# A change to a kernel

A Trainium2 kernel in Tile for eight cores. Each change is traced through the code before it is run; then its result is given, and at the end why.

## The inputs

From the reference program:

~~~python
D_MODEL = 1024
BATCH = 1
SEQ = 512
DEPTH = 2
GRID_W = 64
CTX_LEN = 256
HG_WIDTH = D_MODEL // 2
HG_HEADS = HG_WIDTH // 128
HG_DK = HG_WIDTH // HG_HEADS
HG_DV = HG_DK
ML_WIDTH = D_MODEL - HG_WIDTH
ML_HEADS = 4
ML_DK = ML_WIDTH // ML_HEADS // 2
ML_DV = ML_WIDTH // ML_HEADS
ML_CONV = 3
MIX_WIDTH = HG_WIDTH + ML_WIDTH
PROJ_DIM = 5 * HG_WIDTH + 2 * ML_HEADS * ML_DK + 2 * ML_WIDTH + 4 * ML_HEADS
CHUNK = 64
D_FF = 2816
N_EXPERTS = 8
TOP_K = 2
D_EXPERT = D_FF // TOP_K
DEEPNORM_ALPHA = (2 * DEPTH) ** 0.25
DEEPNORM_BETA = (8 * DEPTH) ** -0.25
LN_EPS = 1e-5
RMS_EPS = 1e-6
kernel_name = "hgrn2_mlstm_hybrid_dit_moe"
_drawn_inputs = setup_float32
def setup_float32(seed: int = 0) -> dict:
    key = jax.random.key(0)
    ks = jax.random.split(key, 24)
    nrm = jax.random.normal
    f32 = jnp.float32
    n_dense = (DEPTH + 1) // 2
    n_moe = DEPTH // 2
    d_in = D_MODEL ** -0.5
    ig_b = 0.1 * nrm(ks[10], (DEPTH, 2, 1, ML_HEADS), f32)
    fg_b = jnp.linspace(3.0, 6.0, ML_HEADS, dtype=f32) + 0.1 * nrm(ks[11], (DEPTH, 2, 1, ML_HEADS), f32)
    return {
        "x": nrm(ks[0], (BATCH, SEQ, D_MODEL), f32),
        "c": nrm(ks[1], (BATCH, D_MODEL), f32),
        "ctx": nrm(ks[2], (BATCH, CTX_LEN, D_MODEL), f32),
        "c_ctx": nrm(ks[3], (D_MODEL,), f32),
        "w_ada": 0.5 * d_in * nrm(ks[4], (DEPTH, D_MODEL, 6 * D_MODEL), f32),
        "b_ada": 0.02 * nrm(ks[5], (DEPTH, 6 * D_MODEL), f32),
        "w_in": d_in * nrm(ks[6], (DEPTH, D_MODEL, PROJ_DIM), f32),
        "ml_conv_w": (ML_CONV ** -0.5) * nrm(ks[7], (DEPTH, ML_CONV, 2 * ML_HEADS * ML_DK), f32),
        "ml_conv_b": 0.02 * nrm(ks[8], (DEPTH, 2 * ML_HEADS * ML_DK), f32),
        "hg_lower_bound": 0.1 * nrm(ks[9], (DEPTH, 2, HG_WIDTH), f32),
        "ml_gate_bias": jnp.concatenate([ig_b, fg_b], axis=2),
        "hg_norm": 1.0 + 0.05 * nrm(ks[12], (DEPTH, HG_HEADS, HG_DV), f32),
        "ml_norm": 1.0 + 0.05 * nrm(ks[13], (DEPTH, ML_HEADS, ML_DV), f32),
        "w_out": DEEPNORM_BETA * (MIX_WIDTH ** -0.5) * nrm(ks[14], (DEPTH, MIX_WIDTH, D_MODEL), f32),
        "ln_g": 1.0 + 0.05 * nrm(ks[15], (DEPTH, 2, D_MODEL), f32),
        "ln_b": 0.02 * nrm(ks[16], (DEPTH, 2, D_MODEL), f32),
        "ffn_w_gate_up": d_in * nrm(ks[17], (n_dense, D_MODEL, 2 * D_FF), f32),
        "ffn_w_down": DEEPNORM_BETA * (D_FF ** -0.5) * nrm(ks[18], (n_dense, D_FF, D_MODEL), f32),
        "router_w": d_in * nrm(ks[19], (n_moe, D_MODEL, N_EXPERTS), f32),
        "router_b": 0.01 * nrm(ks[20], (n_moe, N_EXPERTS), f32),
        "moe_w_gate_up": d_in * nrm(ks[21], (n_moe, N_EXPERTS, D_MODEL, 2 * D_EXPERT), f32),
        "moe_w_down": DEEPNORM_BETA * (D_EXPERT ** -0.5) * nrm(ks[22], (n_moe, N_EXPERTS, D_EXPERT, D_MODEL), f32),
    }
def setup_float32(seed=0):
    import zlib
    import numpy as np
    out = dict(_drawn_inputs(seed))
    spreads = {}
    factors = {'ctx': 6.237,
     'c_ctx': 4.363,
     'b_ada': 4.366,
     'ml_conv_b': 8.0,
     'hg_lower_bound': 23.779,
     'hg_norm': 8.0,
     'ml_norm': 8.0,
     'router_b': 47.431}
    for name, (base, spread) in spreads.items():
        noise = np.random.default_rng([zlib.crc32(name.encode()), seed]).standard_normal(out[name].shape)
        drawn = base * np.exp(spread * noise) if base else spread * noise
        out[name] = __import__('jax').numpy.asarray(drawn.astype(out[name].dtype))
    for name, factor in factors.items():
        out[name] = (out[name] * factor).astype(out[name].dtype)
    return out
def setup_inputs():
    return {k: jnp.asarray(v).astype(jnp.bfloat16) for k, v in setup_float32(0).items()}
~~~

## The kernel

This version passes the check below. Parts that the changes do not touch are left out, as marked.

~~~python
import contextlib
import ml_dtypes
import numpy as np
import concourse.bass as bass
import concourse.tile as tile
from concourse import mybir
F32 = mybir.dt.float32
BF = mybir.dt.bfloat16
U8 = mybir.dt.uint8
ALU = mybir.AluOpType
AF = mybir.ActivationFunctionType
RG = [list(range(8))]
ALPHA = 4.0 ** 0.25
LN_EPS = 1e-5
RMS_EPS = 1e-6
T = 768
LN32 = float(np.log(32.0))
MASKED = (1, 2, 4, 8)
SCAN = (
    """
ms K K2 f F pp:1 O z q c:0 qu:1 qk:1 ku:2 proj:2:0 w:0 l0:0 l0:1 qu:2 mg:0 ku:3
proj:2:1:0 qk:2 w:1 cv:0
lm:1 proj:2:1:1 qu:3 w:2 mg:1 ku:4
lm:2 p:0 qk:3 qu:4 mg:2 cm:0 v:0 cv:1 ku:5 O2:0
lm:3 p:5 c:1 qk:4 qu:5 mg:3 v:1 cs:0 vc:0 cm:1 ku:6 O2:1
lm:4 p:1 qk:5 qu:6 c:4 mg:4 v:2 vc:1 cs:1 ku:7
# ... lines 27 to 33 stand in the diff
proj:2:1:0 qk:2 w:1 cv:0
lm:1 proj:2:1:1 qu:3 w:2 mg:1 ku:4
lm:2 p:0 qk:3 qu:4 mg:2 cm:0 v:0 cv:1 ku:5
lm:3 p:5 c:1 qk:4 qu:5 mg:3 v:1 cs:0 vc:0 cm:1 ku:6
lm:4 p:1 qk:5 qu:6 c:4 mg:4 v:2 vc:1 cs:1 ku:7
# ... lines 39 to 45 stand in the diff
    mybir.EngineType.PE,
    mybir.EngineType.Activation,
    mybir.EngineType.DVE,
    mybir.EngineType.Pool,
    mybir.EngineType.SP,
}
DIRECT = (16, 32, 64)
def input_shard_spec():
    return {
        "w_ada": (None, None, ("core_a", "core_b", "hbm")),
        "b_ada": (None, ("core_a", "core_b", "hbm")),
        "hg_lower_bound": (None, "hbm", ("core_a", "core_b")),
        "ml_gate_bias": (None, "hbm", None, ("core_a", "core_b")),
        "moe_w_gate_up": (None, ("core_a", "core_b", "hbm"), None, None),
        "moe_w_down": (None, ("core_a", "core_b", "hbm"), None, None),
    }
def _consts(nc):
    eye = np.eye(128, dtype=np.float32)
    own = np.zeros((128, 128), np.float32)
    part = 0
    for nts in ((0, 1), (2, 3, 4, 5)):
        for ab in range(2):
            for nt in nts:
                for q in range(8):
                    own[part, 16 * nt + 8 * ab + (7 - q if ab else q)] = 1.0
# ... lines 71 to 108 left out
def kernel(tc, ins, outs):
# ... lines 110 to 119 left out
    with es:
        P1 = es.enter_context(tc.tile_pool(name="consts", bufs=1))
        W = es.enter_context(tc.tile_pool(name="weights", bufs=1))
        FW = es.enter_context(tc.tile_pool(name="ffnw", bufs=7))
# ... lines 124 to 129 left out
        V, S, G, TE, SP = nc.vector, nc.scalar, nc.gpsimd, nc.tensor, nc.sync
        def mm(out, lhsT, rhs, start, stop, **kw):
            TE.matmul(out=out, lhsT=lhsT, rhs=rhs, start=start, stop=stop, **kw)
        def gate(dst, src):
            G.tensor_copy(dst, src)
# ... lines 135 to 137 left out
        def busy(n, w, p=None):
            p = lv("busy") if p is None else p
            for _ in range(n):
# ... lines 141 to 145 left out
        def chunk(name):
            return FW.tile([128, 6144], BF, name=name, tag="ch")
        vrA = P1.tile([28, 128], BF, name="vrA")
        SP.dma_start(out=vrA[8:16, :], in_=ins["c_ctx"][:].rearrange("(k p) -> k p", p=128))
        S.dma_start(out=vrA[0:8, :], in_=ins["c"][0].rearrange("(k p) -> k p", p=128))
        fx = P1.tile([128, 2, 128], BF, name="fx")
        SP.dma_start(out=fx[:], in_=c_fixed[:, :, :])
        S.dma_start(out=vrA[16:28, :], in_=ins["b_ada"][:, :].rearrange("l (k p) -> (l k) p", p=128))
        wada = [chunk("wada0")]
        wsrc = ins["w_ada"][0].rearrange("(k p) n -> p k n", p=128)
        wdst = wada[0][:].rearrange("p (k n) -> p k n", k=8)
        SP.dma_start(out=wdst, in_=wsrc)
        xt = A.tile([128, 6, 1024], BF, name="xt", tag="xt")
        SP.dma_start(out=xt[:, 0:2, :], in_=ins["ctx"][0].rearrange("(t p) f -> p t f", p=128))
        SP.dma_start(out=xt[:, 2:6, :], in_=ins["x"][0].rearrange("(t p) f -> p t f", p=128))
# ... lines 161 to 179 left out
        def load_a(l, after=None):
            w = ins["w_in"][l].rearrange("(k p) n -> p k n", p=128)
            wA = W.tile([128, 8, 3, 128], BF, name=f"wA{l}", tag="wA")
            wV = W.tile([128, 8, 258], BF, name=f"wV{l}", tag="wV")
            gate(wA[0:1, 0, 0, 0:1], after)
            SP.dma_start(out=wA[:, :, 0, :], in_=w[:, :, bass.ds(512 + 512 * d + 128 * h, 128)])
            return wA, wV
        def load_b(l, wA, wV, after=None):
            w = ins["w_in"][l].rearrange("(k p) n -> p k n", p=128)
            if after is not None:
                gate(wA[0:1, 0, 1, 0:1], after)
            SP.dma_start(out=wA[:, :, 1, :], in_=w[:, :, bass.ds(128 * h, 128)])
            for g in range(2):
                SP.dma_start(
                    out=wV[:, :, 256 + g : 257 + g],
                    in_=w[:, :, bass.ds(3584 + 8 * d + h + 4 * g, 1)],
                    allow_slow_non_contiguous=True,
                )
            SP.dma_start(out=wA[:, :, 2, 0:64], in_=w[:, :, bass.ds(2560 + 64 * h, 64)])
            SP.dma_start(out=wA[:, :, 2, 64:128], in_=w[:, :, bass.ds(2816 + 64 * h, 64)])
            SP.dma_start(out=wV[:, :, 0:128], in_=w[:, :, bass.ds(1536 + 128 * h, 128)])
            SP.dma_start(out=wV[:, :, 128:256], in_=w[:, :, bass.ds(3072 + 128 * h, 128)])
        def load_g(l, after=None):
            w = ins["w_in"][l].rearrange("(k p) n -> p k n", p=128)
            wG = W.tile([128, 8, 2, 512], BF, name=f"wG{l}", tag="wG")
            if after is not None:
                gate(wG[0:1, 0, 0, 0:1], after)
            SP.dma_start(out=wG[:, :, 0, :], in_=w[:, :, 2048:2560])
# ... lines 208 to 217 stand in the diff
        def load_ffn(c, after=None):
            ch = chunk("ffc")
            if after is not None:
                gate(ch[0:1, 0:1], after)
            gu = ch[:, 0:4096].rearrange("p (k g n) -> p k g n", k=8, g=2)
            wd = ch[:, 4096:6144].rearrange("p (k n) -> p k n", k=2)
            SP.dma_start(out=gu[:, :, 0, :], in_=fsrc[:, :, 256 * c : 256 * c + 256])
            SP.dma_start(out=gu[:, :, 1, :], in_=fsrc[:, :, 2816 + 256 * c : 3072 + 256 * c])
            SP.dma_start(out=wd, in_=dsrc[:, 2 * c : 2 * c + 2, :])
            return gu, wd
        onesf = P1.tile([128, 128], F32, name="onesf")
        G.memset(onesf[:], 1.0)
        epsc = P1.tile([128, 2], F32, name="epsc")
        V.memset(epsc[:, 0:1], LN_EPS)
        V.memset(epsc[:, 1:2], RMS_EPS)
        def warm(func, src):
            dm = A.tile([1, 1], F32, name="dm", tag="dm", bufs=4)
            S.activation(dm[:], src, func, bias=epsc[0:1, 0:1], scale=0.0)
        warm(AF.Tanh, epsc[0:1, 0:1])
        vcA = P1.tile([128, 28], F32, name="vcA")
        pva = ps("pva")
        mm(pva[:, 0:28], vrA[:], idb[0:28, 0:28], True, True)
        V.tensor_copy(vcA[:], pva[:, 0:28])
        sg = P1.tile([128, 16], F32, name="sg")
        S.activation(sg[:], pva[:, 0:16], AF.Tanh, scale=0.5)
# ... lines 243 to 274 left out
        with tc.collective(replica_groups=RG, shared_outs=[malls[0][:]], sems=1) as cc:
            (recv,) = cc.sems
            inc = cc.remote_dma_broadcast_einops(malls[0][:], mrow0[:], remote_sem=recv, repeat="R p f -> S p R f")
            lwa = load_a(0, mrow0[0:1, 0:1])
            cc.wait_inc(recv, inc, acquire=[malls[0][:]])
        cf = P1.tile([128, 385], F32, name="cf")
        G.dma_start(out=cf[:], in_=c_f32[:, :])
        idf, upper, negm = cf[:, 0:128], cf[:, 128:256], cf[:, 256:384]
        mk = P1.tile([128, 6, 128], U8, name="mk")
        G.dma_start(out=mk[:], in_=c_mask[:, :, :])
        load_b(0, *lwa, malls[0][0:1, 0, 0:1])
        xo = A.tile([96, 1024], BF, name="xo", tag="xo")
        row = 0
        for name, nt in (("ctx", 2), ("x", 4)):
            for off in (8 * pid, (7 - pid) * 8 + 64):
                G.dma_start(
                    out=xo[row : row + 8 * nt, :],
                    in_=ins[name][0].rearrange("(t r) f -> t r f", t=nt)[:, bass.ds(off, 8), :],
                )
                row += 8 * nt
        wG = load_g(0)
        selt = P1.tile([128, 8], F32, name="selt")
        rb = P1.tile([128, 8], BF, name="rb")
        rw = P1.tile([128, 8, 8], BF, name="rw")
        wada.append(chunk("wada1"))
        SP.dma_start(
            out=wada[1][:].rearrange("p (k n) -> p k n", k=8), in_=ins["w_ada"][1].rearrange("(k p) n -> p k n", p=128)
        )
# ... lines 303 to 308 stand in the diff
        def mbc(l, c, m, k0, k1, n):
            return modc[l][:, c, 8 * m + k0 : 8 * m + k1].unsqueeze(2).to_broadcast([128, k1 - k0, n])
        hT = A.tile([128, 8, T], BF, name="hT", tag="hT")
        mods_recv(0)
        gbf = P1.tile([128, 2, 2], F32, name="gbf")
        vc = P1.tile([128, 90], F32, name="vc")
        rwf = P1.tile([128, 8, 8], F32, name="rwf")
        upb = P1.tile([128, 128], BF, name="upb")
        oml1 = P1.tile([128, 1], F32, name="oml1")
        kfc = P1.tile([128, 2, 4], F32, name="kfc")
        for x, v in enumerate((-0.25, 0.25, 0.5, 0.5)):
            V.memset(kfc[:, 0, x : x + 1], v)
        hnorm = P1.tile([128, 16], F32, name="hnorm")
        tapc = P1.tile([128, 2, 3], F32, name="tapc")
        tapt = P1.tile([128, 2, 3], F32, name="tapt")
        def column_consts():
            pvc = lv("pvc")
            mm(pvc[:, 0:90], vrB[:], idb[0:90, 0:90], True, True)
            V.tensor_copy(vc[:], pvc[:, 0:90])
            V.tensor_copy(gbf[:], gb[:])
            V.tensor_sub(oml1[:], vc[:, 80:81], vc[:, 81:82])
        def tap_consts():
            for l in range(2):
                c0, c2 = vc[:, 82 + 3 * l : 83 + 3 * l], vc[:, 84 + 3 * l : 85 + 3 * l]
                for o, x, y in ((0, c0, c2), (2, c2, c0)):
                    G.tensor_scalar_mul(tapc[:, l, o : o + 1], x, ds2[:, 0:1])
                    G.tensor_scalar(tapt[:, l, o : o + 1], y, ds2[:, 1:2], tapc[:, l, o : o + 1], ALU.mult, ALU.add)
                G.tensor_copy(tapt[:, l, 1:2], vc[:, 83 + 3 * l : 84 + 3 * l])
            G.tensor_sub(su6[:], upper[0:6, 0:6], idf[0:6, 0:6])
        su6 = P1.tile([6, 6], F32, name="su6")
        def late_consts():
# ... lines 340 to 345 left out
            G.tensor_scalar_mul(hnorm[:], vc[:, 64:80], 0.5)
# ... lines 347 to 349 left out
        def own_tokens():
            for half in range(2):
                pxo = ps("pxo")
                for k in range(4):
                    mm(pxo[:, 96 * k : 96 * k + 96], xo[:, 512 * half + 128 * k : 512 * half + 128 * k + 128], ownp[0:96, 0:96], True, True)
                V.tensor_copy(xrt[:, 4 * half : 4 * half + 4, :], pxo[:, 0:384].rearrange("p (k t) -> p k t", k=4))
# ... lines 356 to 365 left out
        def lncol(l, i):
            o = (l * 2 + i) * 8
            return vc[:, o : o + 8], vc[:, 32 + o : 40 + o]
# ... lines 369 to 380 left out
        def layer_norm(xr, pv, l, m, i, nctx, ntok):
# ... lines 382 to 385 left out
            for half in range(2):
                k0, k1 = 4 * half, 4 * half + 4
                if nctx:
                    V.tensor_tensor(u[:, k0:k1, 0:nctx], pv[half][:, :, 0:nctx], mbc(l, 1, m, k0, k1, nctx), ALU.mult)
                V.tensor_tensor(
                    u[:, k0:k1, nctx:ntok], pv[half][:, :, nctx:ntok], mbc(l, 0, m, k0, k1, ntok - nctx), ALU.mult
# ... lines 392 to 396 left out
            for half in range(2):
                for c, src in ((0, ub), (1, us)):
                    for k in range(4 * half, 4 * half + 4):
                        mm(
                            pst[:, 128 * c : 128 * c + ntok],
                            onesb[:],
                            src[:, k, 0:ntok],
# ... lines 404 to 414 left out
            S.activation(t0, t0, AF.Sqrt, bias=epsc[:, 0:1])
            if (l, i) != (1, 1):
                warm(AF.Tanh, t0[0:1, 0:1])
# ... lines 418 to 462 left out
        xg = None
        for l in range(2):
            wA, wV = lwa
# ... lines 466 to 478 left out
            def turn(k, part):
                a, b = ((0, 2), (2, 6))[part]
                p = ph[k, part] = (ps if part else lv)("ph")
                for lt in range(a, b):
                    nat = pick(lt, 1 - lt if lt < 2 else 7 - lt)
                    src, f0 = (xg[k // 4], 128 * (k % 4)) if l else (xt, 128 * k)
                    lh = src[:, bass.ds(nat, 1), f0 : f0 + 128].rearrange("p o f -> p (o f)")
# ... lines 486 to 496 left out
            def first_proj(k):
                for i in range(2):
                    mm(sh["p", 0, i][:, 0:384], wA[:, k, 0, :], hT[:, k, 384 * i : 384 * i + 384], k == 0, k == 7)
# ... lines 500 to 535 left out
            gt = A.tile([128, 8, 96], F32, name="gt", tag="gt")
            snd = A.tile([128, 8, 2 * ntok], BF, name="snd", tag="snd")
            otok = A.tile([128, 6, 128], BF, name="otok", tag="otok")
            stb = A.tile([128, 5, 128], BF, name="stb", tag="stb")
            sts = [A.tile([128, 128], F32, name=f"st{x}", tag=f"st{x}") for x in range(2)]
            sv = snd[:].rearrange("p s (y t a q) -> p s y t a q", y=2, t=nto, a=2)
# ... lines 542 to 552 left out
            def proj(j, i, part=None):
# ... lines 554 to 557 left out
                for k in range(8) if part is None else range(4 * part, 4 * part + 4):
                    mm(p[:, 0 : b - a], wA[:, k, j, :], hT[:, k, a:b], k == 0, k == 7)
            def proj_both(j):
                for i in range(2):
                    sh["p", j, i] = ps("pj")
                for k in range(8):
                    for i in range(2):
                        a, b = seg(i)
                        mm(sh["p", j, i][:, 0 : b - a], wA[:, k, j, :], hT[:, k, a:b], k == 0, k == 7)
# ... lines 567 to 596 left out
            def halves(t, hh, half, start):
                return t[:, start:T].rearrange("p (b two e) -> p b two e", two=2, e=hh)[:, :, half, :]
# ... lines 599 to 617 left out
            def kstep(x):
# ... lines 619 to 621 left out
                kv = halves(Kf, hh, 0, 0)
                G.tensor_tensor(kv, kv, fv[:, :, 1].unsqueeze(2).to_broadcast([128, nb, hh]), ALU.mult)
# ... lines 624 to 633 left out
            def first_mm(g):
                if g == 0:
                    sh["pl", 0] = [lv("pl") for _ in GO]
# ... lines 637 to 643 left out
            def levelmm(x):
# ... lines 645 to 647 left out
                if not direct or hh == DIRECT[0]:
                    sh["pl", x] = [lv("pl") for _ in GO]
# ... lines 650 to 672 left out
            def gates_mm():
                pgz = ps("pgz")
                for lt in range(6):
                    for k in range(8):
                        mm(pgz[:, 2 * lt : 2 * lt + 2], hT[:, k, 128 * lt : 128 * lt + 128], wV[:, k, 256:258], k == 0, k == 7)
# ... lines 678 to 795 left out
            def vals(lt):
                pv = sh["pv", lt] = ps("pv")
                for k in range(8):
                    mm(pv[:, 0:256], hT[:, k, 128 * lt : 128 * lt + 128], wV[:, k, 0:256], k == 0, k == 7)
# ... lines 800 to 809 left out
            def kv(x):
# ... lines 811 to 816 left out
            def stt(lt):
                st = sts[lt % 2]
                if lt == 0:
                    V.tensor_copy(st[:], sh["ds", 0])
                else:
                    V.scalar_tensor_tensor(
                        st[:], sts[1 - lt % 2][:], sh["ft"][7][:, lt : lt + 1], sh["ds", lt], ALU.mult, ALU.add
                    )
                G.tensor_copy(stb[:, lt, :], st[:])
# ... lines 826 to 856 left out
            def att_s(j):
                i0 = max(j, lt0) * 128
                wdt = T - i0
                off = sum(m.shape[-1] for m, _ in mat)
# ... lines 861 to 893 left out
            def og(y, part):
# ... lines 895 to 897 left out
                for m in (2 * part, 2 * part + 1):
                    for k in range(8):
                        mm(pgv[:, m, :], wG[:, k, y, 128 * m : 128 * m + 128], ho[:, k, 0:ntok], k == 0, k == 7)
            def og_act(y):
                pgv = sh["pg", y][:, 0:384].rearrange("p (m t) -> p m t", m=4)[:, :, 0:ntok]
                gv = gt[:, 4 * y : 4 * y + 4, 0:ntok]
# ... lines 904 to 908 left out
                else:
                    V.scalar_tensor_tensor(gv, gv, 1.0, nb_, ALU.add, ALU.mult)
            def mods1():
                if l == 0:
                    sh["mrow1"] = mods_send(1)
            def own():
                if l == 0:
                    own_tokens()
            def own2(c):
                if l == 0:
                    own_mod(c)
            def consts():
                if l == 0:
                    column_consts()
            def taps():
                if l == 0:
                    tap_consts()
                for x in range(3):
                    G.tensor_scalar_mul(dg[:, x, :], idb, tapt[:, l, x : x + 1])
            def consts2():
                if l == 0:
                    late_consts()
                    fold(0, 0, 0, 3, 4)
            ops = dict(
                proj=proj, f=feat_f, q=feat_q, F=fprod, qu=qupd, qk=qcst, ku=kstep, lm=levelmm, mg=merge, z=gates_mm, ms=clear, c=chain, p=chain_mm, K=consts, K2=taps, K3=consts2, l0=first_mm, qc=qcast, Z=idle, O2=own2, w=logsig, pp=proj_both, mr=maskrow, cv=conv, cm=conv_mm, cs=conv_silu,
                k=kshift, kc=kshift_copy, v=vals, vc=vals_copy, kt=kt, kv=kv, st=stt, hi=hg_in, hs=hg_state, hx=hg_ship,
                e=att_e, s=att_s, o=att_o, n=att_n, x=att_ship, g=og, ga=og_act, M=mods1, O=own,
            )
# ... lines 937 to 944 stand in the diff
                inc = cc.remote_dma_broadcast_einops(rcv[:], snd[:], remote_sem=recv, rearrange="R p S f -> S p R f")
                cc.wait_inc(recv, inc, acquire=[rcv[:]])
            g1 = rcv[0:1, 0, 0:1]
            if l == 0:
# ... lines 949 to 956 stand in the diff
            for y in range(2):
                for a in range(2):
                    eng = V
                    for s, e in ((0, 2), (2, 6)) if l == 0 else ((0, 4),):
                        eng.tensor_tensor(
                            yv[:, y, :, s:e, a, :], rv[:, :, 0, y, s:e, a, :], rv[:, :, 1, y, s:e, 1 - a, :][:, :, ::-1, :], ALU.add
                        )
            ysq = A.tile([128, 8, 96], BF, name="ysq", tag="otok")
            prc = ps("prc")
            for y in range(2):
                m0, m1 = 4 * y, 4 * y + 4
                S.activation(ysq[:, m0:m1, 0:ntok], y32[:, m0:m1, 0:ntok], AF.Square)
                for m in range(m0, m1):
                    mm(prc[0:ntok, m : m + 1], ysq[:, m, 0:ntok], onesb[:, 0:1], True, True)
            yg = A.tile([128, 8, 96], F32, name="yg", tag="t3b")
            for y in range(2):
                m0, m1 = 4 * y, 4 * y + 4
                V.tensor_tensor(yg[:, m0:m1, 0:ntok], y32[:, m0:m1, 0:ntok], gt[:, m0:m1, 0:ntok], ALU.mult)
            busy(2, 512)
            rsc = A.tile([96, 8], F32, name="rsc", tag="rsc")
            rsh = A.tile([96, 2, 8], BF, name="rsh", tag="rsh")
            S.activation(rsc[0:ntok, :], prc[0:ntok, 0:8], AF.Sqrt, bias=epsc[0:ntok, 1:2], scale=1.0 / 128)
            V.reciprocal(rsc[0:ntok, :], rsc[0:ntok, :])
            V.tensor_copy(rsh[0:ntok, 0, :], rsc[0:ntok, :])
            V.tensor_tensor(rsh[0:ntok, 1, :], rsc[0:ntok, :], rsh[0:ntok, 0, :], ALU.subtract)
            yb = A.tile([128, 8, 96], BF, name="yb", tag="at")
            for y in range(2):
                m0, m1 = 4 * y, 4 * y + 4
                pr = ps("pr")
                prv = pr[:, 0:384].rearrange("p (m t) -> p m t", m=4)[:, :, 0:ntok]
                for m in range(4):
                    for x in range(2):
                        mm(
                            prv[:, m, :],
                            rsh[0:ntok, x, m0 + m : m0 + m + 1].to_broadcast([ntok, 128]),
                            idb[0:ntok, 0:ntok],
                            x == 0,
                            x == 1,
                        )
                V.tensor_tensor(yb[:, m0:m1, 0:ntok], yg[:, m0:m1, 0:ntok], prv, ALU.mult)
            pxs = [ps("px") for _ in range(2)]
            pxv = [p[:, 0:384].rearrange("p (m t) -> p m t", m=4) for p in pxs]
            for mh in range(2):
                for kh in range(2):
                    for m in range(4 * mh, 4 * mh + 4):
# ... lines 1002 to 1008 stand in the diff
                                skip_group_check=True,
                            )
            nt = layer_norm(xres, pxv, l, 2, 0, nctx, ntok)
            if l == 0:
                h2 = modulated(nt, 0, 0, nctx, ntok, BF, "ho")
                pfo = [ps("pfo") for _ in range(2)]
                pfv = [p[:, 0:384].rearrange("p (m t) -> p m t", m=4) for p in pfo]
                acts = {}
                def up(c):
                    gu, _ = ffn[c]
                    pgu = lv("pgu")
                    pguv = pgu[:, 0:384].rearrange("p (g m t) -> p g m t", g=2, m=2)
                    for g in range(2):
                        for m in range(2):
                            for k in range(8):
                                mm(pguv[:, g, m, :], gu[:, k, g, 128 * m : 128 * m + 128], h2[:, k, :], k == 0, k == 7)
                    sl = A.tile([128, 2, 96], F32, name="sl", tag="sl", bufs=2)
                    S.activation(sl[:], pguv[:, 0], AF.Tanh, scale=0.5)
                    ac2 = A.tile([128, 2, 96], BF, name="ac2", tag="ac2", bufs=2)
                    V.scalar_tensor_tensor(sl[:], sl[:], 1.0, pguv[:, 0], ALU.add, ALU.mult)
                    V.scalar_tensor_tensor(ac2[:], sl[:], 0.5, pguv[:, 1], ALU.mult, ALU.mult)
                    acts[c] = ac2
                def down(c):
                    _, wd = ffn[c]
# ... lines 1033 to 1046 left out
                for c in range(1, 11):
                    up(c)
                    down(c - 1)
                    if c == 1:
                        mown1 = sh["mrow1"]
                        with tc.collective(replica_groups=RG, shared_outs=[malls[1][:]], sems=1) as cc:
                            (recv,) = cc.sems
                            inc = cc.remote_dma_broadcast_einops(
                                malls[1][:], mown1[:], remote_sem=recv, repeat="R p f -> S p R f"
                            )
                            cc.wait_inc(recv, inc, acquire=[malls[1][:]])
# ... lines 1058 to 1061 left out
                warm(AF.Sqrt, acts[10][0:1, 0, 0:1])
                down(10)
                xg = [
                    A.tile([128, 6, 512], BF, name="xg0", tag="xt"),
                    FW.tile([128, 6, 512], BF, name="xg1", tag="ch"),
                ]
                xsend = A.tile([96, 1024], BF, name="xsend", tag="xo")
                with tc.collective(replica_groups=RG, shared_outs=[x_[:] for x_ in xg], sems=2) as cc:
# ... lines 1070 to 1072 left out
                    for half in range(2):
                        fs = slice(512 * half, 512 * half + 512)
                        ptk = ps("ptk")
                        for k in range(4):
                            mm(ptk[0:96, 128 * k : 128 * k + 128], hb[:, 4 * half + k, :], idb, True, True)
                        (vcopy if half else scopy)(xsend[:, fs], ptk[0:96, :])
                        incs.append(
                            cc.remote_dma_broadcast_einops(
                                xg[half][:],
                                xsend[:, fs],
                                remote_sem=cc.sems[half],
                                repeat="R (t p) f -> S (R p) t f",
                                sizes={"t": 6, "p": 16},
                            )
                        )
                    for half in range(2):
                        cc.wait_inc(cc.sems[half], incs[half], acquire=[xg[half][:]])
                x2 = affine(nt, 0, 1, ntok)
                ho = hb[:, :, 32:96]
                xres = x2[:, :, 32:96]
                wG = load_g(1, xg[1][0:1, 0, 0:1])
                moe = []
                msrc = ins["moe_w_gate_up"][0, 0].rearrange("(k p) n -> p k n", p=128)
                mdsrc = ins["moe_w_down"][0, 0].rearrange("(k p) n -> p k n", p=128)
                def load_moe(c, after=None):
                    wdt = 256 if c < 5 else 128
                    ch = chunk("moc")
                    if after is not None:
                        gate(ch[0:1, 0:1], after)
                    gu = ch[:, 0:4096].rearrange("p (k g n) -> p k g n", k=8, g=2)
                    wd = ch[:, 4096:6144].rearrange("p (k n) -> p k n", k=2)
                    SP.dma_start(out=gu[:, :, 0, 0:wdt], in_=msrc[:, :, 256 * c : 256 * c + wdt])
# ... lines 1105 to 1112 stand in the diff
                x1 = affine(nt, 1, 0, 64)
                h4b = A.tile([128, 8, 64], BF, name="h4b", tag="ho")
                V.tensor_copy(h4b[:], h4[:, :, 0:64])
                plg = ps("plg")
                for k in range(8):
                    mm(plg[0:64, 0:8], h4[:, k, 0:64], rwf[:, k, :], k == 0, k == 7)
                hsend = A.tile([64, 1024], BF, name="hsend", tag="xo")
                for half in range(2):
                    ptk = ps("ptkm")
                    for k in range(4):
                        mm(ptk[0:64, 128 * k : 128 * k + 128], h4b[:, 4 * half + k, :], idb, True, True)
                    if half == 0:
                        scopy(hsend[:, 0:512], ptk[0:64, :])
                busy(10, 512)
                lg = A.tile([64, 8], F32, name="lg", tag="lg")
                V.tensor_tensor(lg[:], plg[0:64, 0:8], rb[0:64, :], ALU.add)
                t8 = A.tile([64, 8], F32, name="t8", tag="t8")
                V.max(t8[:], lg[:])
                nsum = A.tile([64, 1], F32, name="nsum", tag="nsum")
                V.scalar_tensor_tensor(nsum[:], t8[:, 0:1], -1.0, t8[:, 1:2], ALU.mult, ALU.subtract)
                V.tensor_scalar_mul(nsum[:], nsum[:], 0.5)
                vcopy(hsend[:, 512:1024], ptk[0:64, :])
                cb_ = A.tile([64, 8], F32, name="cb_", tag="cb_")
                iota = A.tile([128, 512], F32, name="iota", tag="mdt")
                G.iota(iota[:], pattern=[[1, 512]], base=1, channel_multiplier=0, allow_small_or_imprecise_dtypes=True)
# ... lines 1138 to 1142 left out
                hs = big[:, 4096:6144].rearrange("p (k n) -> p k n", k=8)
                big2 = A.tile([128, 6144], BF, name="acty", tag="xt")
                actm = big2[:, 0:2816].rearrange("p (m n) -> p m n", m=11)
                ysl = big2[:, 2816:4864].rearrange("p (s f) -> p s f", s=2)
                cg = A.tile([128, 4, 8], F32, name="cg", tag="cg")
                with tc.collective(replica_groups=RG, shared_outs=[hg_, cg[:]], sems=2) as cc:
                    r0, r1 = cc.sems
                    pat = dict(repeat="R (t p) f -> S (R p) t f", sizes={"t": 4, "p": 16})
                    i0 = cc.remote_dma_broadcast_einops(hg_[:, :, 0:512], hsend[:, 0:512], remote_sem=r0, **pat)
                    i1 = cc.remote_dma_broadcast_einops(cg[:], cb_[:], remote_sem=r1, **pat)
                    i0 += cc.remote_dma_broadcast_einops(hg_[:, :, 512:1024], hsend[:, 512:1024], remote_sem=r0, **pat)
                    cc.wait_inc(r1, i1, acquire=[cg[:]])
                    cc.wait_inc(r0, i0, acquire=[hg_])
                V.tensor_tensor(cg[:], cg[:], selt[:].unsqueeze(1).to_broadcast([128, 4, 8]), ALU.mult)
                wt = A.tile([128, 4, 4], F32, name="wt", tag="wt")
                wtk, slot = wt[:, 0, :], wt[:, 2, :]
                V.tensor_reduce(wtk, cg[:], mybir.AxisListType.X, ALU.add)
                mskb = A.tile([128, 4], BF, name="mskb", tag="mskb")
                V.tensor_single_scalar(mskb[:], wtk, 0.0, ALU.is_gt)
                psl = ps("psl")
                mm(psl[:, 0:4], upb[:], mskb[:], True, False, skip_group_check=True)
                for t in range(3):
                    mm(psl[:, t + 1 : 4], onesb[:], mskb[:, t : t + 1].to_broadcast([128, 3 - t]), False, t == 2, skip_group_check=True)
                for t in range(4):
                    mm(psl[:, 4:5], onesb[:], mskb[:, t : t + 1], False, t == 3, skip_group_check=True)
                busy(3, 512)
# ... lines 1169 to 1175 stand in the diff
                    oh = A.tile([128, 4, ns], BF, name="oh", tag="et", bufs=2)
                    for t in range(4):
                        V.tensor_scalar(oh[:, t, :], iota[:, s0 : s0 + ns], slot[:, t : t + 1], 1.0, ALU.is_equal, ALU.mult)
                    if s0 == 0:
                        V.tensor_copy(whl[:, 0, :], wtk)
                        V.tensor_tensor(whl[:, 1, :], wtk, whl[:, 0, :], ALU.subtract)
                    for kk in range(4):
                        pg = lv("pgh")
                        for k in (2 * kk, 2 * kk + 1):
                            o = ns * (k % 2)
                            for t in range(4):
                                mm(pg[:, o : o + ns], hg_[:, t, 128 * k : 128 * k + 128], oh[:, t, :], t == 0, t == 3)
                        (scopy if kk % 2 else vcopy)(
                            hs[:, 2 * kk : 2 * kk + 2, 0:ns], pg[:, 0 : 2 * ns].rearrange("p (k n) -> p k n", k=2)
                        )
                    pds_ = {}
                    def eup(m):
                        gu, _ = moe[m // 2]
                        c0 = 128 * (m % 2)
                        pg = lv("pgm")
                        for g in range(2):
                            for k in range(8):
                                mm(pg[:, ns * g : ns * g + ns], gu[:, k, g, c0 : c0 + 128], hs[:, k, 0:ns], k == 0, k == 7)
                        sl = A.tile([128, 256], F32, name="slm", tag="sq", bufs=2)
                        S.activation(sl[:, 0:ns], pg[:, 0:ns], AF.Tanh, scale=0.5)
                        V.scalar_tensor_tensor(sl[:, 0:ns], sl[:, 0:ns], 1.0, pg[:, 0:ns], ALU.add, ALU.mult)
                        V.scalar_tensor_tensor(actm[:, m, 0:ns], sl[:, 0:ns], 0.5, pg[:, ns : 2 * ns], ALU.mult, ALU.mult)
                    def edown(m):
                        _, wd = moe[m // 2]
                        for st in range(nst):
                            for f in range(2):
                                if m == 0:
                                    pds_[st, f] = ps("pdn")
                                mm(
                                    pds_[st, f][:],
                                    actm[:, m, 128 * st : 128 * st + 128],
# ... lines 1212 to 1218 left out
                    for st in range(nst):
                        for t in range(4):
                            for x in range(2):
                                mm(
                                    pw[:, st : st + 1],
                                    oh[:, t, 128 * st : 128 * st + 128],
                                    whl[:, x, t : t + 1],
                                    t == 0 and x == 0,
                                    t == 3 and x == 1,
                                )
                    wsl = A.tile([128, 2], F32, name="wsl", tag="wsl")
                    V.tensor_copy(wsl[:, 0:nst], pw[:, 0:nst])
                    for st in range(nst):
                        pt = ps("pot")
                        for t in range(4):
                            mm(pt[:, 128 * t : 128 * t + 128], oh[:, t, 128 * st : 128 * st + 128], idb, True, True)
                        scopy(oht[:, st, :], pt[:])
                    for m in range(1, 11):
                        eup(m)
                        edown(m - 1)
                    edown(10)
                    for st in range(nst):
                        S.activation(ysl[:, st, 0:512], pds_[st, 0][:], AF.Copy, scale=wsl[:, st : st + 1])
                        V.tensor_scalar_mul(ysl[:, st, 512:1024], pds_[st, 1][:], wsl[:, st : st + 1])
                    for f in range(8):
                        pd = lv("pso")
                        for st in range(nst):
                            mm(pd[:], ysl[:, st, 128 * f : 128 * f + 128], oht[:, st, :], st == 0, st == nst - 1)
                        pdv = pd[:].rearrange("p (t r q) -> p r t q", t=4, r=8)
                        mv = moh[f // 4][:, :, f % 4, :].rearrange("p r (t q) -> p r t q", t=4)
                        if s0 == 0:
                            (scopy if f % 2 else vcopy)(mv, pdv)
# ... lines 1251 to 1261 stand in the diff
                        moe_block(256, 128)
                        with tc.If(nsel > 384):
# ... lines 1264 to 1271 stand in the diff
                        for x in range(2)
# ... lines 1273 to 1279 stand in the diff
                    x1[:],
                    [pvs[:, 256 * x : 256 * x + 256].rearrange("p (k t) -> p k t", k=4) for x in range(2)],
                    1, 5, 1, 0, 64,
                )
                g, b = lncol(1, 1)
                xb = A.tile([128, 8, 64], BF, name="xb", tag="ho")
                ntv = nt[:, :, 0:64].rearrange("p k (t a q) -> p k a t q", a=2, q=8)
                xsend = A.tile([64, 1024], BF, name="xsendf", tag="xo")
                xf = A.tile([128, 4, 1024], BF, name="xf", tag="xt")
                halves_ = [slice(0, 512), slice(512, 1024)]
                with tc.collective(replica_groups=RG, shared_outs=[xf[:]], sems=2) as cc:
                    incs = []
                    for half in range(2):
                        ptk = ps("ptkf")
                        k0, k1 = 4 * half, 4 * half + 4
                        nv = nt[:, k0:k1, 0:64]
                        V.tensor_tensor(nv, nv, g[:, k0:k1].unsqueeze(2).to_broadcast([128, 4, 64]), ALU.mult)
                        for a in range(2):
                            nva = ntv[:, k0:k1, a, :, ::-1] if a else ntv[:, k0:k1, a]
                            V.tensor_tensor(
                                xb[:, k0:k1, 32 * a : 32 * a + 32].rearrange("p k (t q) -> p k t q", q=8),
                                nva,
                                b[:, k0:k1].unsqueeze(2).unsqueeze(3).to_broadcast([128, 4, 4, 8]),
                                ALU.add,
                            )
                        for k in range(4 * half, 4 * half + 4):
                            mm(ptk[0:64, 128 * (k % 4) : 128 * (k % 4) + 128], xb[:, k, :], idb, True, True)
                        fs = halves_[half]
                        (vcopy if half else scopy)(xsend[:, fs], ptk[0:64, :])
                        inc = 0
                        for a in range(2):
                            inc += cc.remote_dma_broadcast_einops(
                                xf[64 * a : 64 * a + 64, :, fs],
                                xsend[32 * a : 32 * a + 32, fs],
                                remote_sem=cc.sems[half],
# ... lines 1315 to 1317 left out
                        incs.append(inc)
                    ov = out[0].rearrange("(t p) f -> p t f", p=128)
                    for half in range(2):
                        fs = halves_[half]
                        cc.wait_inc(cc.sems[half], incs[half], acquire=[xf[:, :, fs]])
                        SP.dma_start(out=ov[0:64, :, fs], in_=xf[0:64, :, fs])
                        for r, eng in enumerate((S, G, SP, S, G, SP, S, G)):
# ... lines 1325 to 1327 left out
~~~

## The check

Each version is built for the chip and then run in the instruction-level simulator with its race detector on. The run must end, and the outputs must be finite and agree with the reference within bounds. A version can fail by a data race, a semaphore race, a deadlock, NaN or inf, wrong values, a read of memory that it has not written, or a refusal by the build. The simulator fills memory that was never written with NaN and refuses most reads of bytes that still belong to an earlier tile. Tile gives a tile its slot at its first write; tiles of one tag take their slots in the order in which the code first writes them, while other ready work may be reordered; a deadlock over slots is found when the kernel is built. The race detector takes semaphore waits and drains, with what follows from them, as order. Queue order serves between TensorE's matmuls and transposes, except in the row-tile case below; on another engine it does not order a compute instruction's write after an earlier compute instruction's read, whatever the distance. It also counts as data races, when nothing orders them, two engines on one PSUM bank and 32-partition quadrant, reads included; two matmuls from different row tiles of one tiling mode into one bank and quadrant; and two Pool instructions in which different Q7 cores both read or both write the same 16 partitions, the cores being counted from each operand's start partition. A wait on an engine's compute instruction covers its earlier compute instructions. Most reads of SBUF or PSUM bytes last written under another tensor's name are refused, padding included.

## Change 1, to the kernel above

~~~diff
--- before.py
+++ after.py
@@ -27,7 +27,7 @@
 lm:5 c:2 qk:6 qu:7 v:3 p:2 vc:2 k:0 ku:8
 lm:6 c:3 qk:7 qu:8 k:1 v:4 vc:3 kc:0 mr:0 kc:1
 lm:7 mr:1 e:0 s:0 v:5 vc:4 e:1 kt:0 kt:1 s:1 mg:5
-vc:5 kv:0 kv:1 qc e:2 g:0:0 s:2 st:0 st:1 e:3 hi:0 hi:1 st:2 s:3 e:4 g:0:1 st:3 s:4 o:0 e:5 st:4 g:1:0 s:5 hs:0 hs:1 n:0 o:1 hx:0 x:0 hx:1 n:1 x:1 g:1:1 M Z K3 ga:0 ga:1
+vc:5 kv:0 kv:1 qc e:2 s:2 st:0 st:1 e:3 hi:0 hi:1 st:2 s:3 e:4 st:3 s:4 o:0 e:5 st:4 s:5 hs:0 hs:1 n:0 o:1 hx:0 x:0 hx:1 n:1 x:1 g:0:0 g:0:1 ga:0 g:1:0 g:1:1 ga:1 M K3
 """,
     """
 ms K2 f F pp:1 z q c:0 qu:1 qk:1 ku:2 proj:2:0 w:0 l0:0 l0:1 qu:2 mg:0 ku:3
@@ -39,7 +39,7 @@
 lm:5 c:2 qk:6 qu:7 v:3 p:2 vc:2 k:0 ku:8
 lm:6 c:3 qk:7 qu:8 k:1 v:4 vc:3 kc:0 mr:0 kc:1
 lm:7 mr:1 e:0 s:0 v:5 vc:4 e:1 kt:0 kt:1 s:1 mg:5
-vc:5 kv:0 kv:1 qc e:2 g:0:0 s:2 st:0 st:1 e:3 hi:0 hi:1 st:2 s:3 e:4 g:0:1 st:3 s:4 o:0 e:5 st:4 g:1:0 s:5 hs:0 hs:1 n:0 o:1 hx:0 x:0 hx:1 n:1 x:1 g:1:1 M Z K3 ga:0 ga:1
+vc:5 kv:0 kv:1 qc e:2 s:2 st:0 st:1 e:3 hi:0 hi:1 st:2 s:3 e:4 st:3 s:4 o:0 e:5 st:4 s:5 hs:0 hs:1 n:0 o:1 hx:0 x:0 hx:1 n:1 x:1 g:0:0 g:0:1 ga:0 g:1:0 g:1:1 ga:1 M K3
 """,
 )
 ORDERED = {
@@ -208,10 +208,10 @@
             SP.dma_start(out=wG[:, :, 1, :], in_=w[:, :, 3600:4112])
             return wG
         def load_o(l):
-            wO = W.tile([128, 8, 1024], BF, name=f"wO{l}", tag="wG")
+            wO = [chunk("woc")[:, 0:4096].rearrange("p (k n) -> p k n", k=4) for _ in range(2)]
             src = ins["w_out"][l].rearrange("(k p) n -> p k n", p=128)
             for half in range(2):
-                SP.dma_start(out=wO[:, 4 * half : 4 * half + 4, :], in_=src[:, 4 * half : 4 * half + 4, :])
+                SP.dma_start(out=wO[half], in_=src[:, 4 * half : 4 * half + 4, :])
             return wO
         fsrc = ins["ffn_w_gate_up"][0].rearrange("(k p) n -> p k n", p=128)
         dsrc = ins["ffn_w_down"][0].rearrange("(k p) n -> p k n", p=128)
@@ -303,6 +303,7 @@
         SP.dma_start(out=selt[:], in_=c_sel[bass.ds(pid, 1), :, :].rearrange("o e f -> (o e) f"))
         SP.dma_start(out=rb[:], in_=ins["router_b"][0].partition_broadcast(128))
         SP.dma_start(out=rw[:], in_=ins["router_w"][0].rearrange("(k p) e -> p k e", p=128))
+        wO = load_o(0)
         ffn = [load_ffn(c) for c in range(3)]
         def mcol(l, c, m, k):
             return modc[l][:, c, 8 * m + k : 8 * m + k + 1]
@@ -937,8 +938,6 @@
             for step in SCAN[l].split():
                 name, *args = step.split(":")
                 ops[name](*(int(x) for x in args))
-            warm(AF.Sqrt, snd[0:1, 0, 0:1])
-            wO = load_o(l)
             rcv = A.tile([128, 8, 2 * ntok], BF, name="rcv", tag="et", bufs=2)
             with tc.collective(replica_groups=RG, shared_outs=[rcv[:]], sems=1) as cc:
                 (recv,) = cc.sems
@@ -949,8 +948,10 @@
                 ffn += [load_ffn(c, g1) for c in range(3, 6)]
                 ffn += [load_ffn(c) for c in range(6, 11)]
             else:
-                load_moe(4, g1)
+                load_moe(3, g1)
+                load_moe(4)
                 load_moe(5)
+            warm(AF.Sqrt, gt[0:1, 7, 0:1])
             y32 = A.tile([128, 8, 96], F32, name="y32", tag="t3c")
             rv = rcv[:].rearrange("p (h d) (y t a q) -> p h d y t a q", d=2, y=2, t=nto, a=2)
             yv = y32[:, :, 0:ntok].rearrange("p (y h) (t a q) -> p y h t a q", y=2, a=2, q=8)
@@ -1002,7 +1003,7 @@
                         for k in range(4 * kh, 4 * kh + 4):
                             mm(
                                 pxv[m // 4][:, m % 4, 0:ntok],
-                                wO[:, k, 128 * m : 128 * m + 128],
+                                wO[kh][:, k - 4 * kh, 128 * m : 128 * m + 128],
                                 yb[:, k, 0:ntok],
                                 k == 0 and m % 4 == 0,
                                 k == 7,
@@ -1105,8 +1106,8 @@
                     SP.dma_start(out=gu[:, :, 1, 0:wdt], in_=msrc[:, :, 1408 + 256 * c : 1408 + 256 * c + wdt])
                     SP.dma_start(out=wd[:, 0 : wdt // 128, :], in_=mdsrc[:, 2 * c : 2 * c + wdt // 128, :])
                     moe.append((gu, wd))
-                load_moe(0, xg[1][0:1, 0, 0:1])
-                for c in range(1, 4):
+                wO = load_o(1)
+                for c in range(3):
                     load_moe(c)
             else:
                 h4 = modulated(nt, 1, 0, 0, 64, F32, "gt")
@@ -1169,7 +1170,11 @@
                 V.tensor_tensor(slot, psl[:, 0:4], mskb[:], ALU.mult)
                 cnt = A.tile([1, 1], mybir.dt.int32, name="cnt", tag="cnt")
                 V.tensor_copy(cnt[:], psl[0:1, 4:5])
-                moh = [W.tile([128, 8, 4, 64], BF, name="mo", tag=t_) for t_ in ("wG", "wA")]
+                wide = W.tile([128, 2, 2048], BF, name="mo0", tag="wG")
+                moh = [
+                    wide[:, 0, :].rearrange("p (r k t) -> p r k t", r=8, k=4),
+                    W.tile([128, 8, 4, 64], BF, name="mo1", tag="wA")[:],
+                ]
                 whl = A.tile([128, 2, 4], BF, name="whl", tag="whl")
                 def moe_block(s0, ns):
                     nst = ns // 128
@@ -1251,11 +1256,11 @@
                         else:
                             V.tensor_tensor(mv, mv, pdv, ALU.add)
                 rsv = [
-                    W.tile([128, 8, 256], BF, name="rsv0", tag="wV"),
-                    FW.tile([128, 8, 256], BF, name="rsv1", tag="ch"),
+                    W.tile([128, 8, 256], BF, name="rsv0", tag="wV")[:],
+                    wide[:, 1, :].rearrange("p (r f) -> p r f", r=8),
                 ]
                 pvs = ps("pvs")
-                with tc.collective(replica_groups=RG, shared_outs=[r_[:] for r_ in rsv], sems=2) as cc:
+                with tc.collective(replica_groups=RG, shared_outs=rsv, sems=2) as cc:
                     moe_block(0, 256)
                     nsel = nc.values_load(cnt[0:1, 0:1], min_val=0, max_val=512)
                     with tc.If(nsel > 256):
@@ -1264,8 +1269,8 @@
                             moe_block(384, 128)
                     inc = [
                         cc.remote_dma_broadcast_einops(
-                            rsv[x][:],
-                            moh[x][:].rearrange("p r k t -> p r (k t)"),
+                            rsv[x],
+                            moh[x].rearrange("p r k t -> p r (k t)"),
                             remote_sem=cc.sems[x],
                             rearrange="R p S f -> S p R f",
                         )
@@ -1273,7 +1278,7 @@
                     ]
                     warm(AF.Sqrt, moh[0][0:1, 0, 0, 0:1])
                     for x in range(2):
-                        cc.wait_inc(cc.sems[x], inc[x], acquire=[rsv[x][:]])
+                        cc.wait_inc(cc.sems[x], inc[x], acquire=[rsv[x]])
                         for r in range(8):
                             mm(pvs[:, 256 * x : 256 * x + 256], idb, rsv[x][:, r, :], r == 0 and x == 0, r == 7, skip_group_check=True)
                 nt = layer_norm(
~~~

### Trace

Step 1. Hunks in order.
- SCAN[0], last line: the `g` ops move behind `x:1`, `Z` goes, and the tail becomes `g:0:0 g:0:1 ga:0 g:1:0 g:1:1 ga:1 M K3`. PSUM tags of `og`, tile `gt`, and whatever `M` and `K3` write are touched.
- SCAN[1]: the same line.
- `load_o`: `wO` goes from one `wG` tile to two `ch` chunks, viewed [128, 4, 1024].
- Prologue: `wO = load_o(0)` is added before the three `ffn` loads.
- Loop end: `warm(AF.Sqrt, snd...)` and `wO = load_o(l)` are removed.
- After the collective: `load_moe(3, g1)`, then 4 and 5; the warm now reads `gt[0:1, 7, 0:1]`.
- Out projection: `wO[kh][:, k - 4 * kh, ...]`.
- End of layer 0: `wO = load_o(1)`, then `load_moe` 0 to 2.
- MoE: `moh[0]` and `rsv[1]` become halves of `wide` (tag `wG`); `moh[1]` and `rsv[0]` become APs, and the uses follow.

Step 2. SCAN[0], operation by operation. Before, the tail read `... M Z K3 ga:0 ga:1`; now `K3` comes after both `ga`. What does `K3` produce, and does `ga` consume it? `K3=consts2`, and `consts2` runs `late_consts()` and `fold(0, 0, 0, 3, 4)` when `l == 0`. In `late_consts` stands `G.tensor_scalar_mul(hnorm[:], vc[:, 64:80], 0.5)`. That is the only printed write of `hnorm`, which is allocated as `P1.tile([128, 16], F32, name="hnorm")`.

Step 3. Who reads `hnorm`? Sixteen columns are two layers of eight head columns. Columns 0:64 of `vc` are taken by `lncol` (0:32 and 32:64), 80 and 81 by `oml1`, and 82 on by the taps, so 64:80 are the norm weights of `hg_norm` and `ml_norm`, halved. The half belongs to sigmoid(x) = 0.5 (1 + tanh(x/2)). `og_act` ends with `V.scalar_tensor_tensor(gv, gv, 1.0, nb_, ALU.add, ALU.mult)`, which computes (tanh + 1) times `nb_`. The definition of `nb_` lies in the left-out lines 904 to 908.

Step 4. Can the norm weight enter anywhere other than `ga`? After the scan the path is printed: `y32` sums the received halves, `yg = y32 * gt`, `prv` broadcasts the rms reciprocal, `yb = yg * prv`, then the matmul by `wO`, which is a raw DMA of `w_out`. None of these names `hnorm`. The weight has to be inside `gt`, and the rms statistic is taken on `y32` before any weight. So `nb_` is an `hnorm` slice broadcast over tokens. This is inferred from printed lines, not read directly.

Step 5. Run of layer 0 by hand. All of SCAN[0] is visible: its first lines hold `K`, `K2`, `lm`, `p` and so on, and `K3` occurs only at the very end. `ga:0` calls `og_act(0)`, where `hnorm` has no earlier writer. `ga:1` is the same. Then `M` prepares the layer 1 modulation, and only then does `K3` write `hnorm`. Tile takes its dependencies from the traced order, so the later write is recorded as a write after those reads and cannot move ahead of them. Tile also gives `hnorm` its slot at its first write, so the reads come before the tile has any bytes. Layer 1 would find `hnorm` filled, but layer 0 does not. This is certain on every schedule.

Step 6. The rest of the reorder. Does `M` being later hurt? `sh["mrow1"]` is read at `c == 1` of the FFN loop, after the scan, so that closes. `Z` is `idle`; its body is left out. `ga:0` follows `g:0:0 g:0:1`, and `ga:1` follows both parts of `g:1`, so `sh["pg", y]` exists. The moved warm reads `gt` row 7, column 0, written by `ga:1`.

Step 7. Slots of `ch`, seven. First writes: wada0, wada1, wO a, wO b, ffn0, ffn1, ffn2, which fills all seven. ffn3 takes wada0's slot, ffn4 wada1's, ffn5 wO a's, ffn6 wO b's, ffn7 to ffn9 those of ffn0 to ffn2, ffn10 ffn3's. Does a gate on ffn5 block something `wO`'s readers need? wO's last reader is the layer 0 out projection, and between the gate and it the printed lines use V, S and TE beside the SP loads, with no Pool operation. No cycle there. ffn4 needs wada1, released by `M`, which is already traced.

Step 8. Onward: xg1 takes ffn4's slot, wO(1) those of ffn5 and ffn6, moe0 to moe2 those of ffn7 to ffn9, moe3 ffn10's, moe4 xg1's, moe5 wO(1) a's. xg1's last reads are the layer 1 `turn` operations and the `load_g` gate. moe5 waits for the layer 1 out projection, which does not depend on moe5. The list order 0, 1, 2, 3, 4, 5 keeps `moe[m // 2]` right.

Step 9. `wO` indexing: with kh = 0, k runs 0 to 3 on local 0 to 3; with kh = 1, k runs 4 to 7 on local 0 to 3. 4 × 1024 = 4096 elements fit in 6144. Layer 1 uses the `wO` set at the end of layer 0. Correct.

Step 10. `wide`: 2 × 2048 bf16 is 8 KiB, under wG's 16 KiB. `moh[0]` is r=8, k=4, t=64, 2048 elements; `rsv[1]` is 8 × 256, 2048 elements. Can a peer's write into `rsv[1]` meet this core's `moh[0]`? They are elements 2048 to 4095 against 0 to 2047, so the bytes are disjoint, and `wait_inc` acquires `rsv[1]` before the matmul reads it. The slot follows wG(1), whose readers are layer 1's `og`. The uses `moh[x].rearrange` and `rsv[x]` match APs.

Step 11. Weighing. Slots, indices and the shared tile follow through. The fault met first is in layer 0: `ga:0` multiplies by halved norm weights that `K3` has not yet produced. It rests on `nb_` being `hnorm`, which the printed data path leaves as the only place. The forecast is a read of `hnorm` before anything wrote it; NaN through `gt` would be the later form of the same fault.

Verdict before the run: it reads memory that it has not written, or goes out of bounds (chance of passing: 5 in 100).

### Result

The version read memory that it had not written, or went out of bounds.

~~~text
concourse.bass_interp.WorkerFailure: Worker process crashed during simulation: 1 (exit code 1), 2 (exit code 1), 3 (exit code 1), 4 (exit code 1), 5 (exit code 1), 6 (exit code 1), 7 (exit code 1), 8 (exit code 1)
Worker 1 raised RuntimeError: Attempt to read data for sbuf tensor hnorm_283 (id: 48) accessed memory that's uninitialized
(The other workers' errors are in this exception's `raised`, and on stderr.)
~~~

## Trying a fix

Steps 2 to 5 found this fault: the message's `hnorm_283` is the tile `hnorm`, whose only printed write is in `late_consts`, run by `K3`. The changed last line of SCAN[0] puts `K3` behind `ga:0` and `ga:1`. `K3` must precede `ga:0`; in layer 1 it does nothing, so that list can stay.

~~~diff
--- before.py
+++ after.py
@@ -28,5 +28,5 @@
 lm:6 c:3 qk:7 qu:8 k:1 v:4 vc:3 kc:0 mr:0 kc:1
 lm:7 mr:1 e:0 s:0 v:5 vc:4 e:1 kt:0 kt:1 s:1 mg:5
-vc:5 kv:0 kv:1 qc e:2 s:2 st:0 st:1 e:3 hi:0 hi:1 st:2 s:3 e:4 st:3 s:4 o:0 e:5 st:4 s:5 hs:0 hs:1 n:0 o:1 hx:0 x:0 hx:1 n:1 x:1 g:0:0 g:0:1 ga:0 g:1:0 g:1:1 ga:1 M K3
+vc:5 kv:0 kv:1 qc e:2 s:2 st:0 st:1 e:3 hi:0 hi:1 st:2 s:3 e:4 st:3 s:4 o:0 e:5 st:4 s:5 hs:0 hs:1 n:0 o:1 hx:0 x:0 hx:1 n:1 x:1 g:0:0 g:0:1 K3 ga:0 g:1:0 g:1:1 ga:1 M
 """,
     """
~~~

`K3` now writes `hnorm` before either `ga` reads it, and Tile orders the reads after that write. `vc` is filled by `K` in the first line of SCAN[0]. The new risk is `K3` running before `M`, though `M` prepares layer 1's modulation and `fold(0, 0, 0, 3, 4)` likely works on layer 0. A second fault in the `wO` indexing or in `wide` could have been hidden, but the counts of steps 7 to 10 hold, so passing is likely. Chance of passing: 82 in 100.

The patched version passed the check.

The pass confirms that `K3` before `ga:0` supplies the missing write; the patched version was not run on a chip. It is a cure. It keeps the moved `g` operations, the dropped `Z` and `M` at the end, and gives up only `K3` after the gates. That `fold` likely works on layer 0 was a guess at left-out lines; the pass bears out only that `K3` may precede `M`.

## Why change 1 failed

Tile builds its edges from the traced order, so a write that the code makes later is ordered after an earlier read and cannot supply it. The rule that decides the case is the check's stated one: a version can fail by a read of memory that it has not written. Before the change, `M Z K3 ga:0 ga:1` protected these lines.

A chip would be harmed (not run): if `nb_` is the reader, layer 0's gates would be multiplied by whatever those SBUF bytes held.

The trace in hindsight. The forecast before the run was right, and steps 2 to 5 decided it. Step 5 has one false phrase, "the reads come before the tile has any bytes": the simulator read a placed tensor whose bytes existed and were unwritten. The finding does not depend on it. Step 3 gives the last line of `og_act` as its end without saying that it stands under an `else`, so it is printed for one branch only, and "`ga:1` is the same" in step 5 is not shown by the printed lines. Steps 3 and 4 rested on the left-out definition of `nb_`, and step 4 said that it was inferred. The message settles that the tile was read before its write, not which line read it. The seven `ch` slots, the 4096 elements of each `wO` half and the 8 KiB of `wide` recount correctly. The trace named no second fault, and the patched version's pass showed none.

To carry over. When steps in a scripted operation list are reordered, check that the step writing each consumer's constants still stands before its first reader in the traced order; where that step runs only in layer 0, this means before the readers of layer 0 too.
